# A change to a kernel

A Trainium2 kernel in raw Bass. Each change is traced through the code before it is run; then its result is given, and at the end why.

## The inputs

From the reference program:

~~~python
D_MODEL = 1024
BATCH = 1
SEQ = 512
DEPTH = 1
DEC_BATCH = 1
DEC_SEQ = 32
PAST_LEN = 128
CHUNK = 64
N_HEADS = D_MODEL // 128
HEAD_DIM = 64
V_DIM = 2 * HEAD_DIM
QK_WIDTH = N_HEADS * 2 * HEAD_DIM
V_WIDTH = N_HEADS * V_DIM
ROT_DIM = HEAD_DIM // 4
ROPE_THETA = 500000.0
ATTN_SCALE = HEAD_DIM ** -0.5
Q_BLOCK = 128
POOL_WINDOWS = (2, 4, 8, 16)
N_POOL_GROUPS = 4
POOL_WIDTH = D_MODEL // 2
POOL_GROUP_DIM = POOL_WIDTH // N_POOL_GROUPS
POOL_BUF = max(POOL_WINDOWS) - 1
N_EXPERT_GROUPS = 4
EXPERTS_PER_GROUP = 4
N_EXPERTS = N_EXPERT_GROUPS * EXPERTS_PER_GROUP
EXPERT_TOP_K = 2
EXPERT_HIDDEN = D_MODEL // 2
IN_WIDTH = POOL_WIDTH + 2 * QK_WIDTH + V_WIDTH + 2 * D_MODEL
IN_SPLITS = (POOL_WIDTH, POOL_WIDTH + QK_WIDTH, POOL_WIDTH + 2 * QK_WIDTH, POOL_WIDTH + 2 * QK_WIDTH + V_WIDTH)
RMS_EPS = 1e-6
kernel_name = 'hybrid_pool_diffattn_hiermoe_stream_step'
~~~

The reference program's inputs, by name, type and shape:

~~~text
x_prompt: float32 [1, 512, 1024]
x_sample: float32 [1, 32, 1024]
cache_k: float32 [1, 1, 128, 8, 128]
cache_v: float32 [1, 1, 128, 8, 128]
state_pool: float32 [1, 1, 15, 512]
norm_mix_g: float32 [1, 1024]
w_in: float32 [1, 1024, 5632]
b_gate: float32 [1, 2048]
lambda_q1: float32 [1, 64]
lambda_k1: float32 [1, 64]
lambda_q2: float32 [1, 64]
lambda_k2: float32 [1, 64]
subln_g: float32 [1, 128]
pool_w: float32 [1, 4, 128, 128]
pool_scale: float32 [1, 512]
w_pool_branch: float32 [1, 512, 1024]
w_attn_branch: float32 [1, 1024, 1024]
w_out: float32 [1, 1024, 1024]
norm_ffn_g: float32 [1, 1024]
w_router_group: float32 [1, 1024, 4]
b_router_group: float32 [1, 4]
w_router_expert: float32 [1, 4, 1024, 4]
b_router_expert: float32 [1, 4, 4]
w_expert_gate: float32 [1, 16, 1024, 512]
w_expert_up: float32 [1, 16, 1024, 512]
w_expert_down: float32 [1, 16, 512, 1024]
final_norm_g: float32 [1024]
~~~

## The kernel

This version passes the check below. Parts that the changes do not touch are left out, as marked.

~~~python
import math
from contextlib import ExitStack
import concourse.bass as bass
import numpy as np
from concourse import mybir
F32 = mybir.dt.float32
F32R = mybir.dt.float32r
I32 = mybir.dt.int32
ALU = mybir.AluOpType
ACT = mybir.ActivationFunctionType
AX = mybir.AxisListType
P = 128
D = 1024
KD = D // P
SEQ, DEC, PAST = 512, 32, 128
TOK = SEQ + DEC
HALF = TOK // 2
NT = 5
LAST = P - DEC
HEADS, HD, CHUNK = 8, 64, 64
# ... lines 21 to 24 left out
SCALE = HD ** -0.5
LAM_INIT = 0.8 - 0.6 * math.exp(-0.3 * 0)
ROT, THETA = 16, 500000.0
EXPERTS, EG, EPG, HID = 16, 4, 4, 512
Q0, GATE0 = POOLW, POOLW + 3 * D
NEG = -1e30
# ... lines 31 to 40 left out
RA, S, RM = 4, 4, 24
C_ID, C_COS, C_SIN, C_INV, C_TRI, C_ONE = 0, 128, 288, 448, 508, 636
C_IOTA, C_VAL, C_LIST, C_STEP, C_TILE, C_NONE, C_SLOT, C_W = (
# ... lines 44 to 51 left out
    for col, f in ((C_COS, np.cos), (C_SIN, np.sin)):
# ... lines 53 to 72 left out
def build(nc, a, o):
    base0 = nc.sbuf_base
    base0 = (base0 + 63) // 64 * 64
    K = 1024
# ... lines 77 to 89 left out
    with ExitStack() as ctx:
        sem = lambda n: ctx.enter_context(nc.semaphore(n))
# ... lines 92 to 94 left out
        small = region(52 * K)
        cst = small("cst", [P, C_W])
        bg = small("bg", [P, 16])
        psc = small("psc", [P, NG])
        sbg = small("sbg", [P, 1])
        lamv = at("lamv", 98 * K, [P, 4, HD])
        gk = at("gk", 97 * K, [P, KD])
        lame = small("lame", [P, 2])
        nlam = small("nlam", [P, 1])
# ... lines 104 to 117 stand in the diff
        rb = small("rb", [P, EG + EXPERTS])
        idn = small("idn", [P, 2], I32)
        ydn = at("ydn", 98 * K + 128, [P, 2], I32)
        wgh = at("wgh", 98 * K, [P, NT, 2], F32R)
        wgl = at("wgl", 98 * K + 64, [P, NT, 2])
        over = small("over", [P, 1], I32)
        keep = small("keep", [P, NT])
        kept = small("kept", [P, NT], I32)
        ids = small("ids", [P, 1], I32)
        sum15 = small("sum15", [P, 2])
        root15 = small("root15", [P, 1])
        HR = 58 * K + 64
# ... lines 130 to 136 stand in the diff
        kl = hr("kl", [P, SEQ], F32R)
        kth = hr("kth", [P, 2 * P], F32R)
        ktl = hr("ktl", [P, 2 * P], F32R)
        vv = hr("vv", [P, NT + 1, 2, P], F32R)
        vh, vl = vv[:, :, 0, :], vv[:, :, 1, :]
        ath = hr("ath", [P, 4, P], F32R)
        atl = hr("atl", [P, 4, P], F32R)
        assert hr.pos[0] <= 99 * K, hr.pos[0]
# ... lines 145 to 178 left out
        att = at("att", 99 * K, [P, NT, HEADS, P])
# ... lines 180 to 213 left out
        clamped = at("clamped", 96 * K + 256, [P, NT, P])
# ... lines 215 to 218 left out
        ps = ctx.enter_context(nc.psum_tensor("ps", [P, 8, 512], F32))
# ... lines 220 to 225 left out
        dch, ach = sem("dve_chain"), sem("act_chain")
# ... lines 227 to 234 left out
        tr_mm, tr_hi, tr_lo, sc_mm, nb_done, exp_done, am_done, ta_mm, ath_done, atl_done, av_mm, av_ev = (
            sem(n) for n in ("tr_mm", "tr_hi", "tr_lo", "sc_mm", "nb_done", "exp_done", "am_done", "ta_mm",
                             "ath_done", "atl_done", "av_mm", "av_ev"))
        sq_done, cl_done, an_done, at_mm, at_hi, at_lo = sem("sq_done"), sem("clamp_done"), sem("an_done"), sem("at_mm"), sem("at_hi"), sem("at_lo")
# ... lines 239 to 263 left out
        id_m = cst[:, C_ID:C_ID + P]
        col = lambda t: slice(P * t, P * t + P) if t < 4 else slice(TOK - P, TOK)
# ... lines 266 to 274 left out
        for i in range(4):
# ... lines 276 to 279 left out
            if i == 3:
                jobs.append(("last", 0, []))
# ... lines 282 to 284 left out
        GB0 = H0 + 4 * HEADS
        AB0 = GB0 + 8
        O0 = AB0 + 8
        NCH = O0 + 8
        LAST_ROWS, MAP = (next(j for j, (s, i, _) in enumerate(jobs) if (s, i) == v) for v in (("last", 0), ("pl", 1)))
        act_jobs = [j for j, (s, _, _) in enumerate(jobs) if s != "pA"]
# ... lines 291 to 296 stand in the diff
        LAST_TILE = ORDER[-1]
        HALVES = (slice(0, HD), slice(HD, P))
# ... lines 299 to 305 stand in the diff
                return 512 if n == jobs[MAP][2][0] else SLOT
            return WH if n < GB0 else SLOT
        def later_source(n):
            if n < AB0:
                m, q = divmod(n - GB0, 2)
# ... lines 311 to 337 left out
        def _(sp):
# ... lines 339 to 346 left out
            sp.dma_start(x[0:LAST, 4, :], xp[SEQ - LAST:SEQ]).then_inc(x_in[4], 16)
            sp.dma_start(x[LAST:P, 4, :], xs).then_inc(x_in[4], 16)
# ... lines 349 to 397 left out
            def head_out(g):
                sp.wait_ge(rope_done, g + 1)
                sp.sem_inc(sp_go, 1)
                for j, (dp, ds) in enumerate(((new_k, new_ks), (new_v, new_vs))):
                    c = slice(P * (j + 1), P * (j + 2))
                    sp.dma_start(dp[:, g, :].rearrange("(t p) c -> p t c", p=P), qkv[:, 0:4, c]).then_inc(kv_out, 16)
                    sp.dma_start(ds[:, g, :], qkv[LAST:P, 4, c]).then_inc(kv_out, 16)
# ... lines 405 to 431 left out
            early = [4] + list(range(9, RM - 2))
# ... lines 433 to 466 left out
            with sp.If(more > 0):
                with sp.Fori(0, (ROWS - EXPERTS) // 2) as eh:
                    first = sp.snap((2 * eh) % EXPERTS)
# ... lines 470 to 565 left out
        def _(act):
            def hi(n, w=None):
# ... lines 568 to 582 left out
                nc.scalar.activation(split_slot(n)[0][:, 0:w], rawA[:, n % RA, 0:w], ACT.Copy).then_inc(hi_done, 1)
            split = [0]
            def split_to(n):
                while split[0] <= n:
                    hi(split[0])
                    split[0] += 1
            def root(rows, t, scratch, done, src=x):
                roots[0] += 1
                nc.scalar.activation(scratch, src[rows, t, :], ACT.Square, accum_out=rsx[rows, t:t + 1]).then_inc(ach, 1)
                act.wait_ge(ach, roots[0])
                nc.scalar.activation(rsx[rows, t:t + 1], rsx[rows, t:t + 1], ACT.Sqrt, scale=1.0 / D,
                                     bias=eps[rows]).then_inc(done, 1)
# ... lines 595 to 607 left out
            def rows_hi(t):
# ... lines 609 to 613 left out
                nc.scalar.activation(hTh[:, :, c0:c0 + n0].rearrange("p (b k) n -> p b k n", b=2), v,
                                     ACT.Copy).then_inc(xt_hi, 1)
# ... lines 616 to 624 left out
            nc.scalar.activation(U[:, :, BUF + SEQ:US], ps[:, 6, :].rearrange("p (g n) -> p g n", g=4)[:, :, 0:BUF],
                                 ACT.Copy).then_inc(st_ev, 1)
            act.wait_ge(lam_s, 1)
            nc.scalar.activation(lame[:], lame[:], ACT.Exp).then_inc(lam_e, 1)
            act.wait_ge(w_small, 15 * 16)
            for j, (stage, i, chunks) in enumerate(jobs):
# ... lines 631 to 642 left out
                if stage == "u":
                    early, late = (ps[:, b + 2 * h:b + 2 * h + 2, :] for h in range(2))
# ... lines 645 to 647 left out
                    nc.scalar.activation(U[:, 2 * i:2 * i + 2, US:UW], late[:, :, n1:n1 + DEC], ACT.Copy).then_inc(ws_act, 1)
                elif stage == "gA":
# ... lines 650 to 653 left out
                    if i == 0:
                        act.wait_ge(pool_done, 1)
                        nc.scalar.activation(ddh[:], dd[:], ACT.Copy).then_inc(dh_done, 1)
                elif stage == "last":
                    nc.scalar.activation(pst[96:P, :, :], ps[96:P, b:b + 2, :], ACT.Copy).then_inc(ws_act, 1)
# ... lines 659 to 664 left out
            def hi_head(q, n, rnd, w=WH):
# ... lines 666 to 671 left out
                nc.scalar.activation(wh[:, sl, 0:w], rawA[:, sl, 0:w], ACT.Copy).then_inc(hi_done, 1)
            def evacuate(h, tiles=range(NT)):
                for t in tiles:
# ... lines 675 to 678 left out
                    if t == 0 and not (isinstance(h, int) and h == 0):
                        act.wait_ge(kv_out, 64 * h)
                        act.wait_ge(tr_lo, 2 * h)
                        act.wait_ge(vlo_done, h)
                    nc.scalar.activation(qkv[:, t, :], ps[:, t, 0:384], ACT.Copy).then_inc(acc_ev, 1)
            def square(g, t):
# ... lines 685 to 724 stand in the diff
                nc.scalar.activation(vh[:, NT, :], ckv[:, 1, :], ACT.Copy).then_inc(vhi_done, 1)
                act.wait_ge(tr_mm, 2 * g + 1)
                nc.scalar.activation(qh[:, 0:SEQ], ps[:, 5, :], ACT.Copy)
                nc.scalar.activation(kh[:], ps[:, 6, :], ACT.Copy).then_inc(tr_hi, 1)
                act.wait_ge(tr_mm, 2 * g + 2)
                nc.scalar.activation(qh[:, SEQ:TOK], ps[:, 7, LAST:P], ACT.Copy)
# ... lines 731 to 744 stand in the diff
                else:
                    act.wait_ge(gb_mm, b // 2 + 1)
                nc.scalar.activation(gate[:, b, :].rearrange("p (h n) -> p h n", h=2),
                                     ps[:, 2 * (b % 2):2 * (b % 2) + 2, 0:HALF], ACT.Copy).then_inc(gb_ev, 1)
            act.sem_inc(sq_done, NT)
            split_to(H0 + 5)
            act.wait_ge(out_done, 32)
            evacuate(0)
            def head(h, w_next=WH):
# ... lines 754 to 763 stand in the diff
            head(1)
            with act.Fori(2, HEADS - 1) as h:
                head(h)
# ... lines 767 to 782 stand in the diff
            warm(ACT.Sqrt)
            act.wait_ge(ms_done, 1)
            nc.scalar.activation(rsa[:], rsa[:], ACT.Sqrt, scale=1.0 / P).then_inc(rt_done, 1)
            split_to(AB0 + 1)
            def gate_part(b, h):
# ... lines 788 to 792 left out
                nc.scalar.activation(gate[:, b, tc], ps[:, 2 * (b % 2) + h, 0:tc.stop - tc.start], ACT.Copy).then_inc(gb_ev, 1)
            for b in (6, 7):
                gate_part(b, 0)
            for t in range(NT):
# ... lines 797 to 802 left out
                nc.scalar.activation(hTh[:, :, c0:c0 + n0].rearrange("p (b k) n -> p b k n", b=2), v,
                                     ACT.Copy, scale=sbg[:, 0:1]).then_inc(at_hi, 1)
            split_to(AB0 + 3)
            for c in range(KD):
                if c == 0:
                    act.wait_ge(gb_ev, KD + 2)
                nc.scalar.activation(gate[:, c, :], gate[:, c, :], ACT.Sigmoid, bias=bg[:, KD + c:KD + c + 1]).then_inc(gate_done, 1)
            for m in range(4):
                split_to(AB0 + 2 * m + (4 if m < 3 else 5))
                for b in ((slice(2 * m, 2 * m + 2),) if m < 3 else (slice(6, 7), slice(7, 8))):
                    act.wait_ge(ab_sum, m + 1 if m < 3 else b.stop - 3)
                    nc.scalar.activation(mh[:, b, :], mA[:, b, :], ACT.Copy).then_inc(ab_hi, 1)
            nc.scalar.activation(decm_hi, mA[:, :, SEQ:TOK], ACT.Copy).then_inc(ab_hi, 1)
            split_to(NCH - 1)
            def m_hi_split(n, par, c, rnd, first=False):
# ... lines 818 to 823 left out
                nc.scalar.activation(wh[:, (c + 1) % S, :], rawM[:, slot, :], ACT.Copy).then_inc(m_hi, 1)
            for s in range(2 * NT):
# ... lines 826 to 829 left out
                nc.scalar.activation(rsq[:, 512 * (s % 2):512 * (s % 2) + 512], x[:, t, hs], ACT.Square, scale=D ** -0.5,
                                     accum_out=ssx[:, t, m:m + 1]).then_inc(ach, 1)
# ... lines 832 to 836 left out
                nc.scalar.activation(h2T[:, 4 * (s % 2):4 * (s % 2) + 4, :],
                                     ps[:, 4 + s % 2, :].rearrange("p (k n) -> p k n", k=4), ACT.Copy).then_inc(h2_ev, 1)
                if m:
                    act.wait_ge(ach, roots[0])
                    act.wait_ge(eps_added, 1)
                    nc.scalar.activation(rsx[:, i:i + 1], ssx[:, t, 1:2], ACT.Sqrt, bias=ssx[:, t, 0:1]).then_inc(rt_done, 1)
# ... lines 843 to 846 left out
            nc.scalar.activation(rt[:, 8:13, :], rt[:, 8:13, :], ACT.Exp).then_inc(ge_done, 1)
            warm(ACT.Silu)
            def first_rows_hi():
                for b in range(2):
                    act.wait_ge(xg_mm, b + 1)
                    nc.scalar.activation(xh[:, 4 * b:4 * b + 4, :], ps[:, 2 + b, :].rearrange("p (k n) -> p k n", k=4),
                                         ACT.Copy).then_inc(xg_hi, 1)
            def rows_hi(i, par):
                act.wait_ge(xg_mm, i + 2)
                nc.scalar.activation(xh[:].rearrange("p (b k) n -> p b k n", b=2),
                                     ps[:, 2:4, :].rearrange("p b (k n) -> p b k n", k=4), ACT.Copy).then_inc(xg_hi, 1)
            def item(ip, par, row=None, final=False):
# ... lines 859 to 873 left out
                for half in range(2):
# ... lines 875 to 877 left out
                    nc.scalar.activation(hh[:, 2 * half:2 * half + 2, :],
                                         ps[:, 4, 256 * half:256 * half + 256].rearrange("p (k n) -> p k n", k=2),
                                         ACT.Copy).then_inc(hid_hi, 1)
# ... lines 881 to 890 left out
                for b in range(2):
                    nc.scalar.activation(yb[:, par, 512 * b:512 * b + 512], ps[:, 5 + b, :], ACT.Copy,
                                         scale=lw[:, row]).then_inc(y_ev, 1)
# ... lines 894 to 900 left out
            def finish(ip):
# ... lines 902 to 911 left out
                for b in range(2):
# ... lines 913 to 915 left out
                    nc.scalar.activation(sq15[:, hs], yb[:, 1, hs], ACT.Square, accum_out=sum15[:, b:b + 1]).then_inc(ach, 1)
                act.wait_ge(rs15, 1)
                act.wait_ge(ach, roots[0])
                nc.scalar.activation(root15[:], sum15[:, 1:2], ACT.Sqrt, scale=1.0 / D, bias=sum15[:, 0:1]).then_inc(f_rt, 1)
                act.wait_ge(rs15, 2)
                nc.scalar.activation(yb[:, 0, 0:512], xg[:, 1, 0:512], ACT.Copy, scale=root15[:]).then_inc(y15_done, 1)
# ... lines 922 to 931 left out
        def _(dve):
            V = nc.vector
            links = [0]
            def link(ins, base=0):
                links[0] += 1
                ins.then_inc(dch, 1)
                dve.wait_ge(dch, base + links[0])
            def lo(n):
                dve.wait_ge(hi_done, n + 1)
                w = words(n)
                h, l = split_slot(n)
                V.tensor_tensor(l[:, 0:w], rawA[:, n % RA, 0:w], h[:, 0:w].bitcast(F32),
                                ALU.subtract).then_inc(lo_done, 1)
            split = [0]
            def split_to(n):
                while split[0] <= n:
                    lo(split[0])
                    split[0] += 1
            V.memset(eps[:], EPS).then_inc(eps_done, 1)
            V.memset(U[:, :, 0:BUF], 0.0).then_inc(pad_done, 1)
            V.memset(shift[:, 0:1], math.log(MAP_SCALE))
            V.memset(shift[:, 1:2], 0.0)
# ... lines 954 to 971 left out
            for t in range(NT):
# ... lines 973 to 978 left out
                V.tensor_tensor(ol, v, oh, ALU.subtract).then_inc(xt_lo, 1)
                split_to(FIRST_SPLITS[t])
            dve.wait_ge(w_small, 15 * 16)
            for i in range(2):
                ins = V.scalar_tensor_tensor(out=lamv[:, 2 * i, :], in0=lamv[:, 2 * i, :], scalar=1.0,
                                             in1=lamv[:, 2 * i + 1, :], op0=ALU.mult, op1=ALU.mult,
                                             accum_out=lame[:, i:i + 1])
# ... lines 986 to 989 left out
            V.scalar_tensor_tensor(out=nlam[:], in0=lame[:, 1:2], scalar=-LAM_INIT, in1=lame[:, 0:1],
                                   op0=ALU.add, op1=ALU.subtract).then_inc(lam_done, 1)
# ... lines 992 to 1015 left out
            for j, (stage, i, chunks) in enumerate(jobs):
# ... lines 1017 to 1023 left out
                if (stage, i) == ("gA", 1):
                    dve.wait_ge(dh_done, 1)
                    V.tensor_tensor(ddl[:], dd[:], ddh[:].bitcast(F32), ALU.subtract).then_inc(dl_done, 1)
                if stage == "pl":
                    dve.wait_ge(ws_act, count(act_jobs, j))
                    for c in range(2):
                        g = 2 * i + c
                        ins = V.scalar_tensor_tensor(out=pll[:, g, :].rearrange("p (h n) -> p h n", h=2), in0=acc[:, c],
                                                     scalar=psc[:, g:g + 1],
                                                     in1=plh[:, g, :].bitcast(F32).rearrange("p (h n) -> p h n", h=2),
                                                     op0=ALU.mult, op1=ALU.subtract)
# ... lines 1035 to 1043 left out
                        V.tensor_tensor(mv[:, 1], acc[:, 1], gv[:, 1], ALU.mult).then_inc(ws_dve, 1)
            def lo_head(q, n, w=WH):
                sl = (H0 + q) % S
# ... lines 1047 to 1088 stand in the diff
                                ALU.add).then_inc(dec_done, 1)
            def rope(g, lk):
                v = qkv[:, :, 0:256].rearrange("p t (g d) -> p t g d", g=4)
# ... lines 1092 to 1096 left out
                V.tensor_tensor(tmp[0], x1, cos, ALU.mult)
                V.tensor_tensor(tmp[1], x2, sin, ALU.mult)
                V.tensor_tensor(tmp[2], x2, cos, ALU.mult)
# ... lines 1100 to 1106 stand in the diff
                dve.wait_ge(tr_hi, 2 * g + 1)
                V.tensor_tensor(ql[:, 0:SEQ], ps[:, 5, :], qh[:, 0:SEQ].bitcast(F32), ALU.subtract)
                V.tensor_tensor(kl[:], ps[:, 6, :], kh[:].bitcast(F32), ALU.subtract).then_inc(tr_lo, 1)
                dve.wait_ge(tr_hi, 2 * g + 2)
# ... lines 1111 to 1122 stand in the diff
            d1 = links[0] + per_head - per_tail
            def head(h, w_next=WH):
                n = H0 + 4 * h
                first = isinstance(h, int) and h == 1
                base = 0 if first else d1 + per_head * (h - 2)
# ... lines 1128 to 1137 stand in the diff
                    clamp(h - 2, 0, lk)
                attend(h - 1, lambda k: lo_head(k % 4, n + k, WH if k == 3 else w_next), lk)
                assert links[0] == (d1 if first else per_head)
            head(1)
            with dve.Fori(2, HEADS - 1) as h:
                head(h)
# ... lines 1144 to 1155 stand in the diff
            dve.wait_ge(sq_done, NT * (HEADS + 1))
            link(V.tensor_scalar(rsa[:], ssb[:], full, 1.0 / SQ_SCALE, ALU.min, ALU.mult))
            V.tensor_scalar(fin[:], ssb[:], full, 2.0 ** -20, ALU.is_lt, ALU.mult)
            V.tensor_scalar(rsa[:], rsa[:], P * EPS * SQ_SCALE, None, ALU.add).then_inc(ms_done, 1)
            dve.wait_ge(rt_done, NT + 1)
            link(V.reciprocal(rsa[:], rsa[:]))
            link(V.tensor_tensor(rsa[:], rsa[:], fin[:], ALU.mult))
            def scaled(t):
                V.tensor_tensor(att[:, t], att[:, t], rsa[:, t, :].unsqueeze(2).broadcast_to([P, HEADS, P]),
                                ALU.mult).then_inc(an_done, 1)
            def attention_lo(t):
                dve.wait_ge(at_hi, t + 1)
                v, oh, ol = rows_lo(t, AT_BANKS[t])
                V.scalar_tensor_tensor(out=ol, in0=v, scalar=sbg[:, 0:1], in1=oh, op0=ALU.mult,
                                       op1=ALU.subtract).then_inc(at_lo, 1)
# ... lines 1171 to 1182 left out
            for m in range(4):
# ... lines 1184 to 1198 left out
                V.tensor_tensor(mA[:, 2 * m:2 * m + 2, :], mA[:, 2 * m:2 * m + 2, :], gt[:], ALU.add).then_inc(ab_sum, 1)
                dve.wait_ge(ab_hi, m + 1)
                V.tensor_tensor(ml[:, 2 * m:2 * m + 2, :], mA[:, 2 * m:2 * m + 2, :],
                                mh[:, 2 * m:2 * m + 2, :].bitcast(F32), ALU.subtract).then_inc(ab_lo, 1)
            for c in range(2):
                r = lambda v: v.rearrange("p (h n) -> p h n", h=2)
                link(V.tensor_tensor(r(gt[:, c, :]), ps[:, 4 + 2 * c:6 + 2 * c, 0:HALF], r(gate[:, 6 + c, :]), ALU.mult))
                V.tensor_tensor(mA[:, 6 + c, :], mA[:, 6 + c, :], gt[:, c, :], ALU.add).then_inc(ab_sum, 1)
            for c in range(2):
                dve.wait_ge(ab_hi, 4 + c)
                V.tensor_tensor(ml[:, 6 + c, :], mA[:, 6 + c, :], mh[:, 6 + c, :].bitcast(F32), ALU.subtract).then_inc(ab_lo, 1)
# ... lines 1210 to 1213 left out
            def add_half(s):
# ... lines 1215 to 1217 left out
                if t < 4:
                    V.tensor_tensor(x[:, t, hs], ps[:, s % 4, :], x[:, t, hs], ALU.add).then_inc(o_ev, 1)
                else:
                    link(V.tensor_tensor(x[LAST:P, t, hs], ps[2 * DEC:LAST, s % 4, :], x[LAST:P, t, hs], ALU.add))
                    V.tensor_tensor(x[LAST:P, t, hs], ps[LAST:P, s % 4, :], x[LAST:P, t, hs], ALU.add).then_inc(o_ev, 1)
# ... lines 1223 to 1234 left out
            def m_lo_split(c):
                dve.wait_ge(m_hi, c + 1)
                sl = (c + 1) % S
                V.tensor_tensor(wl[:, sl, :], rawM[:, c, :], wh[:, sl, :].bitcast(F32), ALU.subtract).then_inc(m_lo, 1)
# ... lines 1239 to 1247 left out
            V.tensor_scalar(ssx[:, :, 0], ssx[:, :, 0], EPS, None, ALU.add).then_inc(eps_added, 1)
            dve.wait_ge(gb_in, 32)
            for i in range(NT):
                if i == NT - 1:
                    normal_rows(i - 1)
                    dve.wait_ge(lg_mm, 2 * NT - 1)
                    early = lg[:, 0:NT - 1, :]
# ... lines 1255 to 1285 left out
            V.tensor_tensor(ra[1][:], chosen[:, 0], chosen[:, 1], ALU.add).then_inc(sel_done, 1)
            kt = lambda r, n: r.unsqueeze(3).broadcast_to([P, 2, NT, n])
            row = lambda c, n: cst[:, c:c + n].unsqueeze(1).unsqueeze(1).broadcast_to([P, 2, NT, n])
            values = cst[:, C_LIST:C_LIST + 2 * NT].rearrange("p (k t) -> p k t", k=2)
# ... lines 1290 to 1398 left out
            def finish(ip):
# ... lines 1400 to 1422 left out
                V.reciprocal(root15[:], root15[:]).then_inc(rs15, 1)
# ... lines 1424 to 1437 left out
        def _(pe):
            T = nc.tensor
# ... lines 1440 to 1553 left out
            def project(h, j, after={}):
                n = H0 + 4 * h + j // 2
                sl, k = (H0 + j // 2) % S, j % 2
                if k == 0:
                    pe.wait_ge(lo_done, n + 1)
                wc = slice(384 * k, 384 * k + 384)
                for t in range(NT):
                    if j == 0:
                        pe.wait_ge(acc_ev, NT * (h - 1) + t + 1)
                        if t == 4:
                            pe.wait_ge(dec_done, h)
                    if t < 4:
                        ins = three(ps[:, t, 0:384], hTh[:, j, col(t)], hTl[:, j, col(t)], wh[:, sl, wc], wl[:, sl, wc],
                                    j == 0, j == KD - 1)
                    else:
                        both = dec[:, 2 * DEC * j:2 * DEC * j + P]
                        T.matmul(ps[:, t, 0:384], both, wh[:, sl, wc], start=j == 0, stop=False)
                        ins = T.matmul(ps[:, t, 0:384], both, wl[:, sl, wc], start=False, stop=j == KD - 1)
                    if j == KD - 1 and t < 4:
                        ins.then_inc(acc_mm, 1)
                    if t == NT - 1 and k == 1:
                        ins.then_inc(mm_done, 1)
                    if t in after:
                        after[t]()
# ... lines 1578 to 1629 stand in the diff
            def head(h):
                if isinstance(h, int) and h == 1:
# ... lines 1632 to 1646 stand in the diff
            head(HEADS - 1)
            def gate_block(b, after={}):
                if b < 2:
                    pe.wait_ge(acc_ev, NT * (HEADS - 1) + 2 * b + 2)
                else:
                    pe.wait_ge(gb_ev, b - 1)
                for k in range(KD):
                    n = GB0 + 2 * (b // 2) + k // 4
                    if k % 4 == 0:
                        pe.wait_ge(lo_done, n + 1)
                    c0 = 256 * (k % 4) + P * (b % 2)
                    for h in range(2):
                        tc = slice(HALF * h, HALF * (h + 1))
                        ins = three(ps[:, 2 * (b % 2) + h, 0:HALF], wh[:, n % S, c0:c0 + P], wl[:, n % S, c0:c0 + P],
                                    hTh[:, k, tc], hTl[:, k, tc], k == 0, k == KD - 1)
                    if b % 2 and k == 3:
                        ins.then_inc(mm_done, 1)
                    if k == KD - 1:
# ... lines 1665 to 1691 stand in the diff
                    ins = T.transpose(ps[:, AT_BANKS[t] + k // 4, P * (k % 4):P * (k % 4 + 1)], att[:, t, k, :], id_m)
                ins.then_inc(at_mm, 1)
            def gate_part(b, h, after={}):
# ... lines 1695 to 1697 left out
                for k in range(KD):
                    n = GB0 + 2 * (b // 2) + k // 4
# ... lines 1700 to 1925 left out
~~~

## The check

Each version is built for the chip and then run in the instruction-level simulator with its race detector on. The run must end, and the outputs must be finite and agree with the reference within bounds. A version can fail by a data race, a semaphore race, a deadlock, NaN or inf, wrong values, a read of memory that it has not written, or a refusal by the build. The simulator fills memory that was never written with NaN and refuses most reads of bytes that still belong to an earlier tile. The race detector takes semaphore waits and drains, with what follows from them, as order. Queue order serves between TensorE's matmuls and transposes, except in the row-tile case below; on another engine it does not order a compute instruction's write after an earlier compute instruction's read, whatever the distance. It also counts as data races, when nothing orders them, two engines on one PSUM bank and 32-partition quadrant, reads included; two matmuls from different row tiles of one tiling mode into one bank and quadrant; and two Pool instructions in which different Q7 cores both read or both write the same 16 partitions, the cores being counted from each operand's start partition. A wait on an engine's compute instruction covers its earlier compute instructions. Most reads of SBUF or PSUM bytes last written under another tensor's name are refused, padding included.

## Change 1, to the kernel above

~~~diff
--- before.py
+++ after.py
@@ -104,14 +104,14 @@
         eps = small("eps", [P, 1])
         warmed = small("warmed", [P, 1])
         rsx = small("rsx", [P, NT])
-        mx = small("mx", [P, 2, 2])
-        nb = small("nb", [P, 2, 2])
-        esum = small("esum", [P, 2, 2])
-        rinv = small("rinv", [P, 2, 2])
+        mx = small("mx", [P, 2, 2, 2])
+        nb = small("nb", [P, 2, 2, 2])
+        esum = small("esum", [P, 2, 2, 2])
+        rinv = small("rinv", [P, 2, 2, 2])
         rsa = small("rsa", [P, NT, HEADS])
         ssb = small("ssb", [P, NT, HEADS])
         shift = small("shift", [P, 2])
-        ratio = small("ratio", [P, 2])
+        ratio = small("ratio", [P, 2, 2])
         wgt = small("wgt", [P, NT, 2])
         idi = small("idi", [P, ROWS + 2], I32)
         wr = small("wr", [P, KD, EG + EXPERTS])
@@ -130,7 +130,7 @@
         assert small.pos[0] <= HR, small.pos[0]
         hr = region(HR)
         qkv = hr("qkv", [P, NT, 384])
-        E = [hr("E0", [P, 2, 384]), hr("E1", [P, 2, 512])]
+        E = [hr("E0", [P, 2, 512]), hr("E1", [P, 2, 512])]
         qh = hr("qh", [P, TOK], F32R)
         ql = hr("ql", [P, TOK], F32R)
         kh = hr("kh", [P, SEQ], F32R)
@@ -291,6 +291,11 @@
         dve_jobs = [j for j, (s, _, _) in enumerate(jobs) if s in ("pl", "pA")]
         count = lambda js, j: sum(1 for v in js if v <= j)
         WH = 768
+        GROUPS = ((0, 2), (1, 4), (3,))
+        NGR = len(GROUPS)
+        PLACE = {0: 384, 2: 0, 1: 0, 4: 256, 3: 0}
+        def keys_at(t):
+            return slice(PLACE[t], PLACE[t] + (P * (t + 1) if t < 4 else 2 * P))
         FINAL = (0, 4, 1, 2, 3)
         AT_BANKS = (4, 6, 4, 6, 4)
         TOKEN_PARTS = (slice(0, 2 * P), slice(2 * P, TOK))
@@ -299,7 +304,6 @@
         X_BANKS, FIRST_SPLITS = (4, 0, 6, 2, 4), (-1, 0, 1, 2, 3)
         U_CUT = 2 * P
         U_HALVES = (slice(0, U_CUT), slice(U_CUT, TOK))
-        GATE_BLOCKS = {1: (2,), 3: (3,), 5: (4,)}
         IDLE = (3, 2, 24, 6, 24, 0)
         def words(n):
             if n < H0:
@@ -685,40 +689,34 @@
                 act.wait_ge(cl_done, 2 * g + (1 if t < 3 else 2))
                 nc.scalar.activation(clamped[:, t, :], clamped[:, t, :], ACT.Square, scale=SQ_SCALE,
                                      accum_out=ssb[:, t, bass.ds(g, 1)]).then_inc(sq_done, 1)
-            def step(g, s, split_next=None, early=None):
-                if s < NT and not (isinstance(g, int) and g == 0):
-                    square(g - 1, s)
-                if s >= 2:
-                    act.wait_ge(av_mm, NT * g + s - 1)
-                    act.wait_ge(sq_done, NT * g + s - 1)
-                    nc.scalar.activation(att[:, s - 2, g, :], ps[:, 7, 0:P], ACT.Copy, scale=rinv[:, s % 2, 0:1])
-                    nc.scalar.activation(clamped[:, s - 2, :], ps[:, 7, P:2 * P], ACT.Copy,
-                                         scale=rinv[:, s % 2, 0:1]).then_inc(av_ev, 1)
-                if split_next is not None:
-                    split_next()
-                if early is not None:
-                    early()
-                if 1 <= s <= NT:
-                    kb = s if s < NT else 2
-                    act.wait_ge(ta_mm, NT * g + s)
-                    nc.scalar.activation(ath[:, 0:kb, :], ps[:, 7, 0:kb * P].rearrange("p (k n) -> p k n", k=kb),
-                                         ACT.Copy).then_inc(ath_done, 1)
-                if s < NT:
-                    n = P * (s + 1) if s < 4 else 2 * P
-                    if s >= 2:
-                        act.wait_ge(ta_mm, NT * g + s - 1)
-                    elif not (isinstance(g, int) and g == 0):
-                        act.wait_ge(ta_mm, NT * g)
+            def output(g, i):
+                for c, t in enumerate(GROUPS[i]):
+                    if c == 0:
+                        act.wait_ge(av_mm, NGR * g + i + 1)
+                        act.wait_ge(sq_done, NT * g + max(GROUPS[i]) + 1)
+                    scale = rinv[:, i % 2, c, 0:1]
+                    nc.scalar.activation(att[:, t, g, :], ps[:, 7, 2 * P * c:2 * P * c + P], ACT.Copy, scale=scale)
+                    ins = nc.scalar.activation(clamped[:, t, :], ps[:, 7, 2 * P * c + P:2 * P * c + 2 * P], ACT.Copy, scale=scale)
+                ins.then_inc(av_ev, 1)
+            def probs_hi(g, i):
+                act.wait_ge(ta_mm, NGR * g + i + 1)
+                nc.scalar.activation(ath[:], ps[:, 7, :].rearrange("p (k n) -> p k n", k=4), ACT.Copy).then_inc(ath_done, 1)
+            def exponentials(g, i):
+                if i == 2:
+                    act.wait_ge(ta_mm, NGR * g + 1)
+                elif not (isinstance(g, int) and g == 0):
+                    act.wait_ge(ta_mm, NGR * g)
+                for c, t in enumerate(GROUPS[i]):
+                    act.wait_ge(nb_done, NT * g + 2 * i + c + 1)
                     for m in range(2):
-                        act.wait_ge(nb_done, 2 * NT * g + 2 * s + m + 1)
-                        ins = nc.scalar.activation(E[s % 2][:, m, 0:n], ps[:, 5 + m, 0:n], ACT.Exp,
-                                                   bias=nb[:, s % 2, m:m + 1], scale=SCALE,
-                                                   accum_out=esum[:, s % 2, m:m + 1])
-                    ins.then_inc(exp_done, 1)
-            def attend(g, nxt, gate_blocks={}, early=None, behind=None):
+                        ins = nc.scalar.activation(E[i % 2][:, m, keys_at(t)], ps[:, 5 + m, keys_at(t)], ACT.Exp,
+                                                   bias=nb[:, i % 2, c, m:m + 1], scale=SCALE,
+                                                   accum_out=esum[:, i % 2, c, m:m + 1])
+                ins.then_inc(exp_done, 1)
+            def attend(g, nxt, early=None, last=False):
                 act.wait_ge(acc_ev, NT * (g + 1))
                 if not (isinstance(g, int) and g == 0):
-                    act.wait_ge(av_mm, NT * g)
+                    act.wait_ge(av_mm, NGR * g)
                 act.wait_ge(ckv_in, 32 * (g + 1))
                 act.wait_ge(dec_done, g + 1)
                 nc.scalar.activation(vh[:, 0:NT, :], qkv[:, :, 2 * P:3 * P], ACT.Copy)
@@ -731,14 +729,32 @@
                 nc.scalar.activation(kth[:], ps[:, 7, P:3 * P], ACT.Copy).then_inc(tr_hi, 1)
                 nxt(3)
                 nxt(4)
-                for s in range(NT):
-                    for b in gate_blocks.get(s, ()):
-                        gate_block(b)
-                    step(g, s, (lambda: nxt(5)) if s == 2 and not behind else None, early if s == NT - 1 else None)
-                    if behind and s in (2, 3):
-                        nxt(s + 3)
-                for b in gate_blocks.get(NT, ()):
-                    gate_block(b)
+                first = isinstance(g, int) and g == 0
+                if not first:
+                    for t in range(3):
+                        square(g - 1, t)
+                exponentials(g, 0)
+                if last:
+                    gate_block(2)
+                if not first:
+                    for t in range(3, NT):
+                        square(g - 1, t)
+                if not last:
+                    nxt(5)
+                probs_hi(g, 0)
+                exponentials(g, 1)
+                if last:
+                    nxt(5)
+                output(g, 0)
+                if last:
+                    gate_block(3)
+                if early is not None:
+                    early()
+                probs_hi(g, 1)
+                exponentials(g, 2)
+                if last:
+                    nxt(6)
+                    gate_block(4)
             def gate_block(b):
                 if b % 2:
                     act.wait_ge(mm_done, GB0 + b + 1)
@@ -754,10 +770,11 @@
                 n = H0 + 4 * h
                 first = isinstance(h, int) and h == 1
                 if not first:
-                    step(h - 2, NT)
+                    output(h - 2, 1)
+                    probs_hi(h - 2, 2)
                 hi_head(2, n + 2, h)
                 if not first:
-                    step(h - 2, NT + 1)
+                    output(h - 2, 2)
                 attend(h - 1, lambda k: hi_head(k % 4, n + k, h + k // 4, WH if k == 3 else w_next),
                        early=lambda: evacuate(h, (0,)))
                 evacuate(h, range(1, NT))
@@ -767,16 +784,18 @@
             head(HEADS - 1, SLOT)
             act.wait_ge(ws_dve, len(dve_jobs))
             split[0] = GB0 + 2
-            step(HEADS - 2, NT)
+            output(HEADS - 2, 1)
+            probs_hi(HEADS - 2, 2)
             split_to(GB0 + 2)
             gate_block(0)
-            step(HEADS - 2, NT + 1)
+            output(HEADS - 2, 2)
             gate_block(1)
-            attend(HEADS - 1, lambda k: split_to({3: GB0 + 3, 4: GB0 + 5, 5: GB0 + 6, 6: GB0 + 7}[k]), GATE_BLOCKS, behind=True)
-            step(HEADS - 1, NT)
+            attend(HEADS - 1, lambda k: split_to({3: GB0 + 3, 4: GB0 + 5, 5: GB0 + 6, 6: GB0 + 7}[k]), last=True)
+            output(HEADS - 1, 1)
+            probs_hi(HEADS - 1, 2)
             for t in range(3):
                 square(HEADS - 1, t)
-            step(HEADS - 1, NT + 1)
+            output(HEADS - 1, 2)
             gate_block(5)
             for t in range(3, NT):
                 square(HEADS - 1, t)
@@ -1047,42 +1066,39 @@
                 dve.wait_ge(hi_done, n + 1)
                 V.tensor_tensor(wl[:, sl, 0:w], rawA[:, sl, 0:w], wh[:, sl, 0:w].bitcast(F32),
                                 ALU.subtract).then_inc(lo_done, 1)
-            per_head = 3 + 5 * NT
+            per_head = 3 + 2 * NT + 2 * NGR
             per_tail = 4
             def clamp(g, part, lk):
                 tiles = slice(0, 3) if part == 0 else slice(3, NT)
-                dve.wait_ge(av_ev, NT * g + (3 if part == 0 else NT))
+                dve.wait_ge(av_ev, NGR * g + (2 if part == 0 else NGR))
                 dve.wait_ge(sq_done, NT * (g + 1))
                 lk(V.tensor_tensor(att[:, tiles, g, :], att[:, tiles, g, :], clamped[:, tiles, :], ALU.add))
                 V.tensor_scalar(clamped[:, tiles, :], att[:, tiles, g, :], CLAMP, -CLAMP, ALU.min,
                                 ALU.max).then_inc(cl_done, 1)
-            def step(g, s, lk, join=None):
-                if 1 <= s <= NT:
-                    t = s - 1
-                    n = P * (t + 1) if t < 4 else 2 * P
-                    dve.wait_ge(exp_done, NT * g + s)
-                    lk(V.reciprocal(rinv[:, t % 2, :], esum[:, t % 2, :]))
-                    a0, a1 = E[t % 2][:, 0, 0:n], E[t % 2][:, 1, 0:n]
-                    lk(V.scalar_tensor_tensor(out=ratio[:, t % 2:t % 2 + 1], in0=esum[:, t % 2, 0:1],
-                                              scalar=rinv[:, t % 2, 1:2], in1=nlam[:], op0=ALU.mult, op1=ALU.mult))
-                    V.scalar_tensor_tensor(out=a0, in0=a1, scalar=ratio[:, t % 2:t % 2 + 1], in1=a0,
-                                           op0=ALU.mult, op1=ALU.add).then_inc(am_done, 1)
-                if join is not None:
-                    join_sample(join)
-                if s < NT:
-                    n = P * (s + 1) if s < 4 else 2 * P
-                    dve.wait_ge(sc_mm, NT * g + s + 1)
-                    unseen = ps[0:HD, 5:7, n - CHUNK:n] if s < 4 else ps[:, 5:7, 0:LAST]
-                    lk(V.memset(unseen, NEG))
-                    for m in range(2):
-                        lk(V.tensor_reduce(mx[:, s % 2, m:m + 1], ps[:, 5 + m, 0:n], AX.X, ALU.max))
-                        V.scalar_tensor_tensor(out=nb[:, s % 2, m:m + 1], in0=mx[:, s % 2, m:m + 1], scalar=-SCALE,
-                                               in1=shift[:, m:m + 1], op0=ALU.mult, op1=ALU.add).then_inc(nb_done, 1)
-                if 1 <= s <= NT:
-                    kb = s if s < NT else 2
-                    dve.wait_ge(ath_done, NT * g + s)
-                    V.tensor_tensor(atl[:, 0:kb, :], ps[:, 7, 0:kb * P].rearrange("p (k n) -> p k n", k=kb),
-                                    ath[:, 0:kb, :].bitcast(F32), ALU.subtract).then_inc(atl_done, 1)
+            def probs(g, i, lk):
+                n = len(GROUPS[i])
+                dve.wait_ge(exp_done, NGR * g + i + 1)
+                lk(V.reciprocal(rinv[:, i % 2, 0:n, :], esum[:, i % 2, 0:n, :]))
+                lk(V.scalar_tensor_tensor(out=ratio[:, i % 2, 0:n], in0=esum[:, i % 2, 0:n, 0], scalar=nlam[:],
+                                          in1=rinv[:, i % 2, 0:n, 1], op0=ALU.mult, op1=ALU.mult))
+                for c, t in enumerate(GROUPS[i]):
+                    a0, a1 = E[i % 2][:, 0, keys_at(t)], E[i % 2][:, 1, keys_at(t)]
+                    ins = V.scalar_tensor_tensor(out=a0, in0=a1, scalar=ratio[:, i % 2, c:c + 1], in1=a0,
+                                                 op0=ALU.mult, op1=ALU.add)
+                ins.then_inc(am_done, 1)
+            def largest(g, i, lk):
+                dve.wait_ge(sc_mm, NGR * g + i + 1)
+                for t in GROUPS[i]:
+                    r = keys_at(t)
+                    lk(V.memset(ps[0:HD, 5:7, r.stop - CHUNK:r.stop] if t < 4 else ps[:, 5:7, r.start:r.start + LAST], NEG))
+                for c, t in enumerate(GROUPS[i]):
+                    lk(V.tensor_reduce(mx[:, i % 2, c, :], ps[:, 5:7, keys_at(t)], AX.X, ALU.max))
+                    V.scalar_tensor_tensor(out=nb[:, i % 2, c, :], in0=mx[:, i % 2, c, :], scalar=-SCALE, in1=shift[:],
+                                           op0=ALU.mult, op1=ALU.add).then_inc(nb_done, 1)
+            def probs_lo(g, i):
+                dve.wait_ge(ath_done, NGR * g + i + 1)
+                V.tensor_tensor(atl[:], ps[:, 7, :].rearrange("p (k n) -> p k n", k=4), ath[:].bitcast(F32),
+                                ALU.subtract).then_inc(atl_done, 1)
             def join_sample(g):
                 dve.wait_ge(acc_ev, NT * (g + 1))
                 V.tensor_tensor(qkv[LAST:P, 4, :], ps[2 * DEC:LAST, 4, 0:384], qkv[LAST:P, 4, :],
@@ -1100,7 +1116,7 @@
                 lk(V.tensor_tensor(tmp[3], x1, sin, ALU.mult))
                 V.tensor_tensor(x1, tmp[0], tmp[1], ALU.subtract)
                 V.tensor_tensor(x2, tmp[2], tmp[3], ALU.add).then_inc(rope_done, 1)
-            def attend(g, nxt, lk, splits=(1, 2)):
+            def attend(g, nxt, lk, last=False):
                 dve.wait_ge(vhi_done, g + 1)
                 V.tensor_tensor(vl[:, 0:NT, :], qkv[:, :, 2 * P:3 * P], vh[:, 0:NT, :].bitcast(F32), ALU.subtract)
                 V.tensor_tensor(vl[:, NT, :], ckv[:, 1, :], vh[:, NT, :].bitcast(F32), ALU.subtract).then_inc(vlo_done, 1)
@@ -1111,12 +1127,16 @@
                 V.tensor_tensor(ql[:, SEQ:TOK], ps[:, 7, LAST:P], qh[:, SEQ:TOK].bitcast(F32), ALU.subtract)
                 V.tensor_tensor(ktl[:], ps[:, 7, P:3 * P], kth[:].bitcast(F32), ALU.subtract).then_inc(tr_lo, 1)
                 nxt(3)
-                for s in range(NT):
-                    step(g, s, lk)
-                    if s == 0 and not (isinstance(g, int) and g == 0):
-                        clamp(g - 1, 1, lk)
-                    if s in splits:
-                        nxt(s + 3)
+                largest(g, 0, lk)
+                if not (isinstance(g, int) and g == 0):
+                    clamp(g - 1, 1, lk)
+                for i in range(1, NGR):
+                    probs(g, i - 1, lk)
+                    nxt(3 + i + (i - 1) * last)
+                    largest(g, i, lk)
+                    probs_lo(g, i - 1)
+                    if last:
+                        nxt(3 + 2 * i)
             dve.wait_ge(lam_done, 1)
             dve.wait_ge(out_done, 32)
             split_to(H0 + 5)
@@ -1128,10 +1148,11 @@
                 if not first:
                     links[0] = 0
                 lk = lambda ins: link(ins, base)
-                if first:
-                    join_sample(h - 1)
-                else:
-                    step(h - 2, NT, lk, h - 1)
+                if not first:
+                    probs(h - 2, 2, lk)
+                join_sample(h - 1)
+                if not first:
+                    probs_lo(h - 2, 2)
                 rope(h - 1, lk)
                 lo_head(2, n + 2)
                 if not first:
@@ -1144,12 +1165,15 @@
             head(HEADS - 1, SLOT)
             links[0] = d1 + per_head * (HEADS - 2)
             split[0] = GB0 + 2
-            step(HEADS - 2, NT, link, HEADS - 1)
+            probs(HEADS - 2, 2, link)
+            join_sample(HEADS - 1)
+            probs_lo(HEADS - 2, 2)
             rope(HEADS - 1, link)
             split_to(GB0 + 2)
             clamp(HEADS - 2, 0, link)
-            attend(HEADS - 1, lambda k: split_to({3: GB0 + 3, 4: GB0 + 5, 5: GB0 + 6, 6: GB0 + 7}[k]), link, (1, 2, 3))
-            step(HEADS - 1, NT, link)
+            attend(HEADS - 1, lambda k: split_to({3: GB0 + 3, 4: GB0 + 4, 5: GB0 + 5, 6: GB0 + 6, 7: GB0 + 7}[k]), link, True)
+            probs(HEADS - 1, 2, link)
+            probs_lo(HEADS - 1, 2)
             clamp(HEADS - 1, 0, link)
             clamp(HEADS - 1, 1, link)
             full = 2.0 ** 128 * SQ_SCALE ** 2
@@ -1578,52 +1602,46 @@
             def turn(g):
                 pe.wait_ge(rope_done, g + 1)
                 if not (isinstance(g, int) and g == 0):
-                    pe.wait_ge(exp_done, NT * g)
+                    pe.wait_ge(exp_done, NGR * g)
                 for m in range(2):
                     for t in range(4):
                         ins = T.transpose(ps[:, 5 + m, P * t:P * t + P], qkv[:, t, P * m:P * m + P], id_m)
                 ins.then_inc(tr_mm, 1)
                 if not (isinstance(g, int) and g == 0):
-                    pe.wait_ge(av_ev, NT * g)
+                    pe.wait_ge(av_ev, NGR * g)
                 for m in range(2):
                     T.transpose(ps[:, 7, P * m:P * m + P], qkv[:, 4, P * m:P * m + P], id_m)
                 pe.wait_ge(ckv_in, 32 * (g + 1))
                 T.transpose(ps[:, 7, 2 * P:3 * P], ckv[:, 0, :], id_m).then_inc(tr_mm, 1)
-            def scores(g, t):
-                if t == 0:
+            def scores(g, i):
+                if i == 0:
                     pe.wait_ge(tr_lo, 2 * g + 1)
                 else:
-                    if t == 4:
-                        pe.wait_ge(tr_lo, 2 * g + 2)
-                    pe.wait_ge(exp_done, NT * g + t)
-                n = P * (t + 1) if t < 4 else 2 * P
-                for low_q, low_k in ((False, False), (True, False), (False, True)):
-                    for m, r in enumerate(HALVES):
-                        keys = (kl if low_k else kh)[r, 0:n] if t < 4 else (ktl if low_k else kth)[r, :]
-                        ins = T.matmul(ps[:, 5 + m, 0:n], (ql if low_q else qh)[r, col(t)], keys,
-                                       start=not (low_q or low_k), stop=low_k)
+                    pe.wait_ge(tr_lo, 2 * g + 2)
+                    pe.wait_ge(exp_done, NGR * g + i)
+                for t in GROUPS[i]:
+                    for low_q, low_k in ((False, False), (True, False), (False, True)):
+                        for m, r in enumerate(HALVES):
+                            keys = (kl if low_k else kh)[r, 0:P * (t + 1)] if t < 4 else (ktl if low_k else kth)[r, :]
+                            ins = T.matmul(ps[:, 5 + m, keys_at(t)], (ql if low_q else qh)[r, col(t)], keys,
+                                           start=not (low_q or low_k), stop=low_k)
                 ins.then_inc(sc_mm, 1)
-            def turn_probs(g, t):
-                pe.wait_ge(am_done, NT * g + t + 1)
-                if t:
-                    pe.wait_ge(av_ev, NT * g + t)
-                for kb in range(t + 1 if t < 4 else 2):
-                    ins = T.transpose(ps[:, 7, P * kb:P * kb + P], E[t % 2][:, 0, P * kb:P * kb + P], id_m)
+            def turn_probs(g, i):
+                pe.wait_ge(am_done, NGR * g + i + 1)
+                if i:
+                    pe.wait_ge(av_ev, NGR * g + i)
+                for k in range(4):
+                    ins = T.transpose(ps[:, 7, P * k:P * k + P], E[i % 2][:, 0, P * k:P * k + P], id_m)
                 ins.then_inc(ta_mm, 1)
-            def values(g, t):
-                pe.wait_ge(atl_done, NT * g + t + 1)
-                vs = range(t + 1) if t < 4 else (4, NT)
-                for kb, v in enumerate(vs):
-                    T.matmul(ps[:, 7, 0:2 * P], ath[:, kb, :], vv[:, v], start=kb == 0, stop=False)
-                    ins = T.matmul(ps[:, 7, 0:P], atl[:, kb, :], vv[:, v, 0, :], start=False, stop=kb == len(vs) - 1)
+            def values(g, i):
+                pe.wait_ge(atl_done, NGR * g + i + 1)
+                for c, t in enumerate(GROUPS[i]):
+                    vs = range(t + 1) if t < 4 else (4, NT)
+                    k0, o0 = PLACE[t] // P, 2 * P * c
+                    for kb, v in enumerate(vs):
+                        T.matmul(ps[:, 7, o0:o0 + 2 * P], ath[:, k0 + kb, :], vv[:, v], start=kb == 0, stop=False)
+                        ins = T.matmul(ps[:, 7, o0:o0 + P], atl[:, k0 + kb, :], vv[:, v, 0, :], start=False, stop=kb == len(vs) - 1)
                 ins.then_inc(av_mm, 1)
-            def attend_step(g, s):
-                if s >= 2:
-                    values(g, s - 2)
-                if s < NT:
-                    scores(g, s)
-                if 1 <= s <= NT:
-                    turn_probs(g, s - 1)
             project_first()
             for j in range(2, KD):
                 project(0, j)
@@ -1632,15 +1650,16 @@
                     project(h, 0)
                     project(h, 1)
                 else:
-                    project(h, 0, {0: lambda: values(h - 2, 3), NT - 1: lambda: turn_probs(h - 2, 4)})
-                    project(h, 1, {3: lambda: values(h - 2, 4)})
+                    project(h, 0, {0: lambda: values(h - 2, 1), NT - 1: lambda: turn_probs(h - 2, 2)})
+                    project(h, 1, {3: lambda: values(h - 2, 2)})
                 turn(h - 1)
                 project(h, 2)
-                for s in range(NT):
-                    if s >= 2:
-                        values(h - 1, s - 2)
-                    scores(h - 1, s)
-                    project(h, s + 3, {1: lambda: turn_probs(h - 1, s - 1)} if s else {})
+                scores(h - 1, 0)
+                project(h, 3)
+                project(h, 4, {3: lambda: scores(h - 1, 1)})
+                project(h, 5, {1: lambda: turn_probs(h - 1, 0)})
+                project(h, 6, {0: lambda: values(h - 1, 0), 3: lambda: scores(h - 1, 2)})
+                project(h, 7, {1: lambda: turn_probs(h - 1, 1)})
             head(1)
             with pe.Fori(2, HEADS - 1) as h:
                 head(h)
@@ -1665,27 +1684,22 @@
                         ins.then_inc(mm_done if b % 2 else gb_mm, 1)
                     if k in after:
                         after[k]()
-            gate_block(0, {3: lambda: values(HEADS - 2, 3), KD - 1: lambda: turn_probs(HEADS - 2, 4)})
-            gate_block(1, {5: lambda: values(HEADS - 2, 4)})
-            turn(HEADS - 1)
             last = HEADS - 1
-            def values_scores(s):
-                values(last, s - 2)
-                scores(last, s)
-            gate_block(2, {3: lambda: scores(last, 0), 7: lambda: scores(last, 1)})
-            gate_block(3, {1: lambda: turn_probs(last, 0), 3: lambda: values_scores(2),
-                           5: lambda: turn_probs(last, 1), 7: lambda: values_scores(3)})
-            gate_block(4, {1: lambda: turn_probs(last, 2), 3: lambda: values_scores(4),
-                           5: lambda: turn_probs(last, 3), 7: lambda: values(last, 3)})
-            gate_block(5, {1: lambda: turn_probs(last, 4), 4: lambda: values(last, 4)})
+            gate_block(0, {3: lambda: values(last - 1, 1), KD - 1: lambda: turn_probs(last - 1, 2)})
+            gate_block(1, {5: lambda: values(last - 1, 2)})
+            turn(last)
+            gate_block(2, {3: lambda: scores(last, 0)})
+            gate_block(3, {2: lambda: scores(last, 1), 3: lambda: turn_probs(last, 0), 7: lambda: values(last, 0)})
+            gate_block(4, {2: lambda: scores(last, 2), 4: lambda: turn_probs(last, 1), 6: lambda: values(last, 1)})
+            gate_block(5, {1: lambda: turn_probs(last, 2), 4: lambda: values(last, 2)})
             def turn_attention(t):
                 pe.wait_ge(an_done, t + 1)
                 if t == 0:
                     pe.wait_ge(acc_ev, NT * HEADS)
                     pe.wait_ge(dec_done, HEADS)
-                    pe.wait_ge(exp_done, NT * HEADS)
+                    pe.wait_ge(exp_done, NGR * HEADS)
                 elif t == 1:
-                    pe.wait_ge(av_ev, NT * HEADS)
+                    pe.wait_ge(av_ev, NGR * HEADS)
                 else:
                     pe.wait_ge(at_lo, t - 1)
                 for k in range(KD):
~~~

### Trace

1. Inventory, in diff order.
   - Statistics `mx`, `nb`, `esum`, `rinv`, `ratio` gain a tile axis.
   - `E0` grows from 2x384 to 2x512 floats.
   - `GROUPS`, `NGR`, `PLACE`, `keys_at` appear and `GATE_BLOCKS` goes.
   - ACT: `step` becomes `output`, `probs_hi`, `exponentials`. They touch banks 5, 6, 7, `E`, `esum`, `ath`, `att`, `clamped` and the semaphores `ta_mm`, `nb_done`, `exp_done`, `av_mm`, `av_ev`.
   - ACT `attend`, `head` and the tail are reordered.
   - DVE: `per_head`, `clamp`, `probs`, `largest`, `probs_lo`, `attend`, `head` and the tail change (`dch`, `sc_mm`, `nb_done`, `am_done`, `atl_done`).
   - PE: `turn`, `scores`, `turn_probs`, `values`, the interleave with `project`, the gate blocks and `turn_attention` change.

2. Placement. Group 0 holds tile 2 at columns 0:384 and tile 0 at 384:512. Group 1 holds tile 1 at 0:256 and tile 4 at 256:512. Group 2 is tile 3 at 0:512. Every group fills 512 columns, so the four whole-block transposes of `E[i % 2][:, 0, ...]` read only written bytes. That is why `E0` must be 512 wide.

3. Space. The printed `hr` tensors sum to 7680 + 4096 + 4096 + 2176 + 2176 + 2048 + 2048 + 1024 + 1024 + 6144 + 2048 + 2048 = 36608 bytes. From 58K + 64 = 59456 that ends at 96064, below 99K = 101376 and below `clamped` at 98560. Fixed tensors in the omitted lines cannot be checked. `small` grows by 72 bytes before rounding; its total cannot be formed because `C_W` is left out.

4. Does a second `start=True` in one bank spoil the first tile? In `scores(g, 0)`, tile 0 finishes all three products at 384:512 before tile 2 starts at 0:384. The Trainium skill's PSUM page says the flag clears bits over the bank and leaves data, and tile 0 adds nothing later. `values` likewise finishes 0:256 before opening 256:512. The two row tiles use banks 5 and 6 separately. No fault here.

5. DVE chain count. A loop head links `probs(h-2, 2)` 2, rope 1, `clamp` part 0 1, `largest(0)` 4, `clamp` part 1 1, `probs(0)` 2, `largest(1)` 4, `probs(1)` 2, `largest(2)` 2, total 19. `per_head` = 3 + 10 + 6 = 19. Head 1 lacks two clamps and one `probs`, so it has 15 = 19 - 4. The tail base after heads 2..7 is `d1 + per_head * 6`. The counts agree.

6. Operands. `tensor_reduce` takes `ps[:, 5:7, keys_at(t)]`, [P,2,n], into `mx[:, i % 2, c, :]`, [P,2]. `ratio` is esum0 * nlam * rinv1 over [P,n], the same product as before. The `nb` instruction takes `shift[:]` of [P,2]. Each has at most one PSUM input. Legal.

7. Are the banks 5 and 6 accesses ordered between ACT and DVE? DVE, group 0 of g = 0, waits `sc_mm` >= 1 and memsets both tiles. For c = 0 it runs `lk(V.tensor_reduce(mx[:, i % 2, c, :], ps[:, 5:7, keys_at(t)], ...))` on columns 384:512 of banks 5 and 6, then writes `nb` with `.then_inc(nb_done, 1)`, giving 1. For c = 1 it runs the second `tensor_reduce`, reading columns 0:384 of banks 5 and 6, and the second `nb` gives 2.
   ACT runs `exponentials(0, 0)`. For c = 0 it does `act.wait_ge(nb_done, NT * g + 2 * i + c + 1)`, which is >= 1, then `nc.scalar.activation(E[i % 2][:, m, keys_at(t)], ps[:, 5 + m, keys_at(t)], ACT.Exp, ...)`, reading bank 5 and then bank 6.

8. Does anything else hold ACT's first Exp until DVE's second reduce is done, or the reverse? The reduce is followed by a wait on `dch` only, which DVE itself raises. Before it in `largest` there is only the `sc_mm` wait and earlier DVE links. ACT's earlier waits in `attend(0, ...)` are `acc_ev`, `ckv_in`, `dec_done`, `tr_mm`, and whatever `nxt` waits on, all issued ahead of the exponentials; none names the second reduce, whose completion is shown by `nb_done` = 2. ACT asks for 2 only at c = 1, after both c = 0 Exps. So the second reduce on banks 5 and 6 and the first two Exps on those banks are unordered on all 128 partitions.

9. Do different columns excuse this? The Trainium skill's PSUM page says collisions go by bank and quadrant, reads against reads included, disjoint columns as well. The check counts the same. The removed code raised `nb_done` after each map: ACT then read bank 5 while DVE reduced bank 6, and entered bank 6 only after the next increment. The new reduce spans both banks, and the increment now separates tiles, not banks. The suspicion becomes a finding. It recurs in group 1 (waits 3 and 4, tiles 1 and 4) for every head. Group 2 has one tile and is free of it.

10. Remaining buffers. Rewriting `E` and `esum` slot 0 in group 2 waits `ta_mm` >= 3g + 1, which follows `am_done` 3g + 1. `rinv` slot 0 is rewritten by `probs(g, 2)` after `exp_done` 3g + 3, an ACT increment behind `output(g, 0)`. `nb` slot 0 is rewritten behind `sc_mm` 3g + 3, itself behind `exp_done` 3g + 2. These hold.

11. Bank 7: `turn_probs(g, 1)` waits `av_ev` 3g + 1, `values(g, i)` waits `atl_done`, and DVE's `probs_lo` waits `ath_done`. `turn(g)` waits `av_ev` 3g before its second part. For deadlock, `scores(g, 1)` needs `exp_done` 3g + 1, which needs DVE's `largest(g, 0)` and PE's `scores(g, 0)`, both earlier. `turn_probs(g, 0)` needs `am_done` before DVE waits `sc_mm` for group 1. No cycle appears in the printed lines.

12. Weighing. Values, counts and progress look sound. The missing order on banks 5 and 6 is met in the first attention head's first group, and it is structural: the second reduce starts right after the increment that releases ACT. A data race through a PSUM bank conflict is forecast. The residual doubt is layout in omitted lines.

Verdict before the run: it fails with a data race (chance of passing: 4 in 100).

### Result

The version failed with a data race.

~~~text
PsumBankConflict: PSUM bank conflict (core 0): Activation READ(ps) and the earlier DVE READ(ps) both use PSUM bank 5, partitions 0-31, and nothing orders them: the earlier instruction is DVE instruction #100 and engine Activation is only synchronized with DVE instructions through #99.
Prior Instruction I-2831 : DVE TensorReduce out=[dt.float32@mx_63_set+2:[[8, 128], [1, 2]]] in=[dt.float32@ps_set+2560:[[4096, 128], [512, 2], [1, 384]]] op=AluOpType.max axis=AxisListType.X  update:S[dve_chain]++1
Current Instruction I-1352 : ACT Activation wait:S[nb_done]>=1 out=[dt.float32@E0_86_set+384:[[1024, 128], [1, 128]], dt.float32@esum_65_set:[[8, 128], [1, 1]]] in=[dt.float32@ps_set+2944:[[4096, 128], [1, 128]], dt.float32@nb_64_set:[[8, 128], [1, 1]], 0.125, 0] func=ActivationFunctionType.Exp 
~~~

## Trying a fix

Steps 7 to 9 found this fault. DVE TensorReduce I-2831 reads 384 columns (tile 2) of banks 5 and 6; ACT Exp I-1352 (tile 0, 128 columns at 384) waits only for `nb_done` >= 1, so ACT is synchronized through DVE #99, not #100. A group's first Exp must await its last `nb_done`.

~~~diff
--- before.py
+++ after.py
@@ -707,6 +707,6 @@
                 elif not (isinstance(g, int) and g == 0):
                     act.wait_ge(ta_mm, NGR * g)
+                act.wait_ge(nb_done, NT * g + 2 * i + len(GROUPS[i]))
                 for c, t in enumerate(GROUPS[i]):
-                    act.wait_ge(nb_done, NT * g + 2 * i + c + 1)
                     for m in range(2):
                         ins = nc.scalar.activation(E[i % 2][:, m, keys_at(t)], ps[:, 5 + m, keys_at(t)], ACT.Exp,
~~~

The three waits become 5g + 2, 5g + 4 and 5g + 5, exactly the counts DVE reaches at the end of each `largest`. Both reduces then precede every Exp of their group, and the next group's memsets already follow `exp_done` through `sc_mm`. DVE waits on nothing from ACT inside `largest`, so no cycle arises. No count or space changes. A fault hidden behind this early one, likely in a left-out line, remains the main risk. Chance of passing: 87 in 100.

The patched version passed the check.

The run confirms that waiting for a group's last `nb_done` removes the conflict and that the build, counts and values hold in the simulator; the patched version was not run on a chip. The patch cures the fault in groups 0 and 1 alike. The overlap of an Exp with a reduce of the same group that it removes is the race itself; the old overlap by bank had already gone when change 1 made one reduce span both banks. The grouping itself is kept.

## Why change 1 failed

The deciding rule is in the check's statement and the Trainium skill's PSUM page: two engines may not be unordered on one bank and quadrant. Reads and disjoint columns count.

The old code was protected by reducing `ps[:, 5 + m, 0:n]` and raising `nb_done` once per map, so each increment released exactly one bank.

A chip would likely be harmed where the two reads overlap in time (not run): the page gives ScalarE-read with VectorE-read collisions as measured, raising error 1004 and returning wrong data.

The trace in hindsight. The forecast was right. Steps 7 to 9 decided it, and they hold.

Recounted: 36608 bytes ending at 96064; 72 bytes of growth before rounding; 19 links per head; 15 in head 1; group 1 waits of 3 and 4 at g = 0.

Step 5's count for rope has one printed link, on `tmp[3]`; that there is no other rests on left-out lines. Step 8 left open what `nxt` waits on; "only synchronized with DVE instructions through #99" settles that for this pair. Group 1 has the same form in the code, though the failing run stopped before showing it. The pass of the patched version bears out steps 10 to 12 where they found no other fault, and with them step 3's layout as far as the check reaches.

To carry over. When PSUM work is regrouped so that one instruction spans several banks, check that each semaphore increment still means the releasing engine has finished with the whole bank the waiter enters, not merely with the waiter's columns.
